# A change to a kernel

A Trainium2 kernel in raw Bass for eight cores. Each change is traced through the code before it is run; then its result is given, and at the end why.

## The inputs

From the reference program:

~~~python
D_MODEL = 1024
BATCH = 8
SEQ = 2048
DEPTH = 1
N_HEADS_A = 8
HEAD_DIM_A = 64
V_DIM_A = 2 * HEAD_DIM_A
QK_WIDTH = N_HEADS_A * 2 * HEAD_DIM_A
ATTN_WIDTH = N_HEADS_A * V_DIM_A
Q_BLOCK = 128
N_GROUPS_B = 8
CHUNK = 128
GMLP_WIDTH = 1024
GROUP_DIM_B = GMLP_WIDTH // N_GROUPS_B
N_BUCKETS = 32
MAX_DISTANCE = 128
D_FF = 2816
N_SUBLAYERS = 3
N_BRANCHES = 2
EPS = 1e-6
COL_Q = 0
COL_K = COL_Q + QK_WIDTH
COL_V = COL_K + QK_WIDTH
COL_U = COL_V + ATTN_WIDTH
COL_GV = COL_U + GMLP_WIDTH
COL_GATE = COL_GV + GMLP_WIDTH
IN_COLS = COL_GATE + N_BRANCHES * D_MODEL
kernel_name = "hybrid_diffattn_gmlp_macaron_adaln"
def setup_inputs(seed: int = 0) -> dict:
    key = jax.random.key(seed)
    ks = jax.random.split(key, 32)
    f32 = jnp.float32
    L, D = DEPTH, D_MODEL
    def nrm(k, shape, fan_in):
        return jax.random.normal(k, shape, f32) * (fan_in ** -0.5)
    def gain(k, shape):
        return 1.0 + 0.05 * jax.random.normal(k, shape, f32)
    return {
        "x": jax.random.normal(ks[0], (BATCH, SEQ, D), f32),
        "c": jax.random.normal(ks[1], (BATCH, D), f32),
        "w_ada": nrm(ks[2], (L, D, N_SUBLAYERS * 3 * D), D) * 0.5,
        "b_ada": 0.02 * jax.random.normal(ks[3], (L, N_SUBLAYERS * 3 * D), f32),
        "w_ffn1_gate": nrm(ks[4], (L, D, D_FF), D),
        "w_ffn1_up": nrm(ks[5], (L, D, D_FF), D),
        "w_ffn1_down": nrm(ks[6], (L, D_FF, D), D_FF),
        "w_in": nrm(ks[7], (L, D, IN_COLS), D),
        "q_norm_g": gain(ks[8], (L, HEAD_DIM_A)),
        "k_norm_g": gain(ks[9], (L, HEAD_DIM_A)),
        "lam_q1": 0.1 * jax.random.normal(ks[10], (L, HEAD_DIM_A), f32),
        "lam_k1": 0.1 * jax.random.normal(ks[11], (L, HEAD_DIM_A), f32),
        "lam_q2": 0.1 * jax.random.normal(ks[12], (L, HEAD_DIM_A), f32),
        "lam_k2": 0.1 * jax.random.normal(ks[13], (L, HEAD_DIM_A), f32),
        "subln_g": gain(ks[14], (L, V_DIM_A)),
        "rel_bias_table": 0.5 * jax.random.normal(ks[15], (N_BUCKETS, N_HEADS_A), f32),
        "gmlp_ln_g": gain(ks[16], (L, GMLP_WIDTH)),
        "gmlp_ln_b": 0.02 * jax.random.normal(ks[17], (L, GMLP_WIDTH), f32),
        "w_spatial": nrm(ks[18], (L, N_GROUPS_B, CHUNK, CHUNK), CHUNK),
        "b_spatial": 1.0 + 0.05 * jax.random.normal(ks[19], (L, N_GROUPS_B, CHUNK), f32),
        "w_a_proj": nrm(ks[20], (L, ATTN_WIDTH, D), ATTN_WIDTH),
        "w_b_proj": nrm(ks[21], (L, GMLP_WIDTH, D), GMLP_WIDTH),
        "w_o": nrm(ks[22], (L, D, D), D),
        "w_ffn2_gate": nrm(ks[23], (L, D, D_FF), D),
        "w_ffn2_up": nrm(ks[24], (L, D, D_FF), D),
        "w_ffn2_down": nrm(ks[25], (L, D_FF, D), D_FF),
    }
~~~

## The kernel

This version passes the check below. Parts that the changes do not touch are left out, as marked.

~~~python
import math
import numpy as np
from contextlib import ExitStack
import concourse.bass as bass
import concourse.mybir as mybir
from concourse.bass_utils import run_bass_kernel_spmd
F32 = mybir.dt.float32
BF16 = mybir.dt.bfloat16
U8 = mybir.dt.uint8
AF = mybir.ActivationFunctionType
ALU = mybir.AluOpType
D = 1024
S = 2048
DFF = 2816
NCH = 8
NT = 4
TB = 512
H = 8
EPS = 1e-6
COL_Q, COL_K, COL_V, COL_U, COL_GV, COL_GATE = 0, 1024, 2048, 3072, 4096, 5120
SLOT = 6144
NSLOT = 3
NFG = 11
LAM_INIT = 0.8 - 0.6 * math.exp(-0.3 * 0)
A_BADA = 0
A_GQ = 72
A_GK = 73
A_GSUB = 74
A_LAM = 75
A_ID = A_LAM + 256
A_GSB = A_ID + 128
NA = A_GSB + 128
B_TRI = 0
B_WST = 128
B_LNG = B_WST + 1024
B_LNB = B_LNG + 8
B_BS = B_LNB + 8
NB = B_BS + 1024
def _pk(W, c0, c1):
    n = c1 - c0
    return np.ascontiguousarray(W[:, c0:c1].reshape(8, 128, n).transpose(1, 0, 2).reshape(128, 8 * n))
Q_PLAN = {3: [("u", 0), ("b", 0), ("att", 0), ("att", 2), ("att", 4), ("att", 6), ("a", 2)],
# ... lines 43 to 45 left out
def slice_list():
    order = [("ada", k) for k in range(18)] + [("ffn1", g) for g in range(NFG)]
    order += [(k, i) for k in ("u", "gv") for i in range(2)] + [("b", i) for i in range(4)]
    order += [("att", h) for h in range(H)] + [("a", i) for i in range(4)] + [("wo", i) for i in range(2)]
    return order + [("ffn2", g) for g in range(NFG)]
def slice_size(kind):
    return {"ada": 4096, "ffn1": 6144, "ffn2": 6144, "att": 3072}.get(kind, 4096)
# ... lines 53 to 83 left out
        parts.append(a.astype(np.float32, copy=False))
    return np.ascontiguousarray(np.concatenate(parts, axis=1))
def rel_bucket_np(n):
    n = np.asarray(n)
    max_exact = 16
    nf = np.maximum(n, 1).astype(np.float32)
    large = max_exact + (np.log(nf / np.float32(max_exact)) / np.float32(math.log(128 / max_exact))
                         * np.float32(32 - max_exact)).astype(np.int32)
    large = np.minimum(large, 31)
    return np.where(n < max_exact, n, large)
def build_consts(inp):
    cA = np.zeros((128, NA), np.float32)
    cA[:, A_BADA:A_BADA + 72] = inp["b_ada"][0].reshape(72, 128).T
    cA[:, A_GQ] = np.tile(inp["q_norm_g"][0], 2)
    cA[:, A_GK] = np.tile(inp["k_norm_g"][0], 2)
# ... lines 99 to 118 left out
def slice_offsets():
    offs, o = {}, 0
    for key in slice_list():
        offs[key] = o
        o += slice_size(key[0])
    return offs, o
Q_ORDER = (7, 0, 6, 1, 5, 2, 4, 3)
UNITS = (("q", 3), ("k", 0), ("k", 1), ("k", 2), ("k", 3), ("q", 0), ("q", 2), ("q", 1))
UNIT_RANK = {("q", 3): 1, ("q", 0): 2, ("q", 2): 3, ("q", 1): 4, ("k", 0): 1, ("k", 1): 2, ("k", 2): 3, ("k", 3): 4}
MM_TURNS = (0, 8, 9, 16, 18, 24, 27, 32)
NRM_TURNS = (3, 11, 12, 19, 21, 27, 30, 35)
V_TURNS = (4, 14, 22, 29)
T0 = -20
LAG_T = 6
def attention_steps():
    return [(h, Qb, jp) for h in range(H) for Qb in Q_ORDER for jp in range(Qb + 1)]
def attention_fill():
    fill = {}
    for u in range(8):
        fill.setdefault(T0 + 2 * u, []).append(("mm", 0, u))
        fill.setdefault(T0 + 2 * u + 3, []).append(("nrm", 0, u))
    for u in range(4):
        fill.setdefault(T0 + 1 + 4 * u, []).append(("v", 0, u))
    for h in range(1, H):
        for kind, turns in (("mm", MM_TURNS), ("nrm", NRM_TURNS), ("v", V_TURNS)):
            for u, t in enumerate(turns):
                fill.setdefault(36 * (h - 1) + t, []).append((kind, h, u))
    return fill
def ring_table(order, banks):
    bank, before = {}, {}
    for n, key in enumerate(order):
        bank[key] = banks[n % len(banks)]
        before[key] = order[n - len(banks)] if n >= len(banks) else None
    return bank, before
def ffn1_steps():
    out = [("sq", 0), ("sum", 0), ("rs", 0), ("sq", 1), ("sum", 1), ("rs", 1)]
    out += [("ada", k) for k in range(4)] + [("nt", 0), ("G", 0, 0), ("G", 0, 1), ("nt", 1)]
    out += [("sq", 2), ("sum", 2), ("rs", 2), ("G", 1, 0), ("G", 1, 1), ("nt", 2)]
    out += [("sq", 3), ("sum", 3), ("rs", 3), ("G", 2, 0), ("G", 2, 1), ("nt", 3), ("G", 3, 0), ("G", 3, 1)]
    out += [("ada", 4), ("ada", 5)]
    halves = [("D", i, p) for i in range(44) for p in range(2)]
    at = 0
    def down():
        nonlocal at
        key = halves[at]
        out.append(key)
        at += 1
        i, p = key[1:]
        if p == 1 and 7 <= i <= 40 and (i - 7) % 3 == 0:
            out.append(("ada", 6 + (i - 7) // 3))
        if p == 1 and i >= 40:
            if i > 40:
                out.append(("sum", 4 + i - 41))
                out.append(("rs", 4 + i - 41))
            if i > 41:
                out.append(("mod", 4 + i - 42))
            if i < 43:
                out.append(("sq", 4 + i - 40))
    down()
    down()
    for i in range(4, 44):
        out.append(("G", i, 0))
        down()
        if i < 8:
            down()
        out.append(("G", i, 1))
        down()
    while at < 88:
        down()
    return out
def ffn2_steps():
    out = [("mod", 9), ("G", 0, 0), ("sqh", 11, 0), ("G", 0, 1), ("sqh", 11, 1)]
    for i in range(44):
        for p in range(2):
            if i < 43:
                out.append(("G", i + 1, p))
            out.append(("D", i, p))
            if (i, p) == (0, 1):
                out += [("sum", 11), ("rs", 11), ("mod", 10)]
            if (i, p) == (1, 0):
                out.append(("mod", 11))
    return out
def ffn_banks(steps):
    ring = []
    for key in steps:
        if key[0] == "D":
            ring += [("down", key[1], 4 * key[2] + d) for d in range(4)]
        elif key[0] in ("sum", "ada"):
            ring.append(key)
    return ring_table(ring, (4, 5, 6, 7))
# ... lines 209 to 216 left out
        for half in range(2):
# ... lines 218 to 241 left out
def last_steps(NS):
    out = []
    for n in range(8):
        out.append(("turn", NS + n))
        if n % 2 == 0:
            out.append(("ag", n // 2))
    for n in range(32):
        out.append(("ay", n))
        if n + 4 < 32:
            out.append(("ag", n + 4))
    return out
def build_program():
    nc = bass.Bass("TRN2", target_bir_lowering=False)
    offs, WTOT = slice_offsets()
    steps = attention_steps()
    NS = len(steps)
# ... lines 258 to 267 left out
    F_STEPS = (ffn1_steps(), ffn2_steps())
    G_STEPS = gmlp_steps()
    A_STEPS = last_steps(NS)
# ... lines 271 to 277 left out
    xT_d = nc.dram_tensor("xT", [D, S], F32, kind="ExternalInput").ap()
    cv_d = nc.dram_tensor("cv", [128, 8], F32, kind="ExternalInput").ap()
    cA_d = nc.dram_tensor("cA", [128, NA], F32, kind="ExternalInput").ap()
    cB_d = nc.dram_tensor("cB", [128, NB], F32, kind="ExternalInput").ap()
    cC_d = nc.dram_tensor("cC", [32, 264], F32, kind="ExternalInput").ap()
    wb_d = nc.dram_tensor("wblob", [128, WTOT], F32, kind="ExternalInput").ap()
    out_d = nc.dram_tensor("outT", [D, S], F32, kind="ExternalOutput").ap()
    scr_h = nc.dram_tensor("ebscr", [8, 384], BF16, kind="Internal")
    xs_d = nc.dram_tensor("xspill", [NT, 128, 8 * TB], F32, kind="Internal").ap()
    xT_v = xT_d.rearrange("(c p) t -> p c t", p=128)
    out_v = out_d.rearrange("(c p) t -> p c t", p=128)
    with ExitStack() as st:
        def sem(name):
            return st.enter_context(nc.semaphore(name))
        ARENA = 212000
        arena = st.enter_context(nc.sbuf_tensor("arena", [128, ARENA], U8))
        psum = st.enter_context(nc.psum_tensor("psum", [128, 8, 512], F32))
        def view(off, dtype, n):
            nb = n * (4 if dtype == F32 else 2)
            assert off % 4 == 0 and off + nb <= ARENA, (off, nb)
            return arena[:, off:off + nb].bitcast(dtype)
        class Room:
            def __init__(self, at, end):
                self.at, self.end = at, end
            def take(self, dtype, n):
                v = view(self.at, dtype, n)
                self.at += ((n * (4 if dtype == F32 else 2) + 3) // 4) * 4
                assert self.at <= self.end, (self.at, self.end)
                return v
        X_OFF, H_OFF, W_OFF = 0, 65536, 98304
        C_OFF = W_OFF + 36864
        P_OFF = C_OFF + 9216
        U_OFF = P_OFF + 32768
        xb = [view(X_OFF + T * 16384, F32, 8 * TB).rearrange("p (c t) -> p c t", c=8) for T in range(NT)]
        hb = [view(H_OFF + T * 8192, BF16, 8 * TB).rearrange("p (c t) -> p c t", c=8) for T in range(NT)]
        def h_tok(kc, t0, n):
            return hb[t0 // TB][:, kc, t0 % TB:t0 % TB + n]
        fslot = [view(W_OFF + i * 12288, BF16, 6144) for i in range(3)]
        qslot = [view(W_OFF + i * 8192, BF16, 4096) for i in range(4)]
        ada_w = [view((H_OFF if k < 4 else P_OFF) + 8192 * (k % 4), BF16, 4096) for k in range(18)]
# ... lines 318 to 342 left out
            def __init__(self, at):
                r = Room(at, at + 32768)
                self.sq = [r.take(BF16, TB) for _ in range(8)]
                self.tmp = [r.take(F32, TB) for _ in range(2)]
                self.rs = [r.take(F32, TB) for _ in range(4)]
                self.sg = [r.take(F32, TB) for _ in range(2)]
                self.hid = [r.take(BF16, 2 * TB).rearrange("p (j t) -> p j t", j=2) for _ in range(4)]
        fr = [FfnRoom(U_OFF), FfnRoom(P_OFF)]
        norm_room = [fr[0], fr[0], fr[1]]
        norm_sh = [modT[:, 0:8], modT[:, 24:32], modT[:, 48:56]]
        norm_sc = [der[:, 0:8], der[:, 16:24], der[:, 24:32]]
# ... lines 354 to 356 left out
        mbuf = view(U_OFF, BF16, 8 * S).rearrange("p (c t) -> p c t", c=8)
        tbr = [view(U_OFF + 32768, F32, TB), view(W_OFF + 32768, F32, TB), view(W_OFF + 34816, F32, TB)]
        room = Room(X_OFF, X_OFF + 32768)
        cBs = room.take(F32, NB)
        wTm = room.take(BF16, 1024).rearrange("p (g t) -> p g t", g=8)
        gfb = [room.take(F32, 1024) for _ in range(2)]
        vnb = [room.take(BF16, 1024) for _ in range(3)]
        tmpb = [room.take(F32, TB) for _ in range(2)]
        stb = [room.take(F32, 18) for _ in range(3)]
        tri = cBs[:, B_TRI:B_TRI + 128]
# ... lines 367 to 373 left out
        VW = 130
# ... lines 375 to 380 left out
        rcb = [room.take(F32, 8) for _ in range(4)]
        ssb = [room.take(F32, 8) for _ in range(4)]
        junkb = [room.take(F32, 128) for _ in range(2)]
        qfb = [room.take(F32, TB) for _ in range(4)]
        room.at = max(room.at, X_OFF + 49152)
        psqb = [room.take(BF16, TB) for _ in range(3)]
        plrb = [room.take(F32, TB) for _ in range(3)]
        room = Room(X_OFF + 49152, H_OFF)
        tga = [room.take(F32, TB) for _ in range(4)]
        tya = [room.take(F32, TB) for _ in range(2)]
        s_const = sem("const_loaded")
        s_x = [sem("x_loaded%d" % T) for T in range(NT)]
        s_adaw = [sem("ada_slot_loaded%d" % i) for i in range(4)]
        s_wf = [sem("ffn_slot_loaded%d" % i) for i in range(3)]
        s_wd0 = sem("first_down_loaded")
        s_wq = [sem("slot_loaded%d" % i) for i in range(4)]
        s_set = sem("constants_set")
        s_lam = sem("lambda_steps")
        s_lexp = sem("lambda_exps")
        s_silc = sem("silu_of_c")
        s_ebm = sem("bias_row_mm")
        s_ebx = sem("bias_row_exp")
        s_ebw = sem("bias_row_stored")
        s_eb = sem("bias_tile_loaded")
        s_ada = sem("ada_mm")
        s_mod = sem("mod_added")
        s_der = sem("mod_derived")
        s_sq = sem("norm_squares")
        s_sum = sem("norm_sums")
        s_ln = sem("norm_logs")
        s_rs = sem("norm_rs")
        s_nt = sem("first_norm_scaled")
        s_h1 = sem("first_h_written")
        s_nx = sem("norm_scaled")
        s_h = sem("h_written")
        s_gate = [sem("gate_mm%d" % f) for f in range(2)]
        s_up = [sem("up_mm%d" % f) for f in range(2)]
# ... lines 418 to 420 left out
        s_res = [sem("residual%d" % f) for f in range(2)]
        s_xs = [sem("x_parked%d" % T) for T in range(NT)]
        s_xr = [sem("x_back%d" % T) for T in range(NT)]
        s_cB = sem("gmlp_consts_loaded")
        s_wm = sem("spatial_masked")
# ... lines 426 to 477 left out
        def q_loaded(key):
            slot, n = q_place[key]
            return s_wq[slot], 16 * (n + 1)
        def q_slot(key):
            return qslot[q_place[key][0]]
        def f_slot(f, g):
            return (g + 2 * f) % 3
        def f_loaded(f, g):
            return s_wf[f_slot(f, g)], 16 * ((0, (4, 4, 3)[f_slot(f, g)])[f] + g // 3 + 1)
        def w8(ap, n):
            return ap.rearrange("p (k n) -> p k n", k=n)
        def qk_done(n):
            h, u = divmod(n, 8)
            what, T = UNITS[u]
            return (s_qn if what == "q" else s_kn), 4 * h + UNIT_RANK[UNITS[u]]
        def sp_program(sp):
            sp.dma_start(out=cA[:], in_=cA_d).then_inc(s_const, 16)
            sp.dma_start(out=cvs[:], in_=cv_d).then_inc(s_const, 16)
            sp.dma_start(out=cC[0:32, :], in_=cC_d).then_inc(s_const, 16)
            for T in range(NT):
                if T == 2:
                    sp.wait_ge(s_adaw[3], 16)
                sp.dma_start(out=xb[T], in_=xT_v[:, :, T * TB:(T + 1) * TB]).then_inc(s_x[T], 16)
            sp.wait_ge(s_ebx, 1)
            sp.dma_start(out=scr_h.ap(), in_=ebrow[0:8, :]).then_inc(s_ebw, 16)
            sp.wait_ge(s_ebw, 16)
            for k in range(128):
                sp.dma_start(out=EB2[k:k + 1, :, :],
                             in_=bass.AP(scr_h, 127 - k, [[0, 1], [384, 8], [1, 256]])).then_inc(s_eb, 16)
            for T in range(NT):
                sp.wait_ge(s_res[0], 8 * (40 + T) + 8)
                sp.dma_start(out=xs_d[T], in_=view(X_OFF + T * 16384, F32, 8 * TB)).then_inc(s_xs[T], 16)
            sp.wait_ge(s_nx, 16)
            sp.wait_ge(s_sq, 48)
            sp.wait_ge(s_xs[0], 16)
            sp.wait_ge(s_xs[1], 16)
            sp.dma_start(out=cBs[:], in_=cB_d).then_inc(s_cB, 16)
            sp.wait_ge(s_a, 64)
            for T in range(NT):
                sp.wait_ge(s_xs[T], 16)
                if T == 3:
                    sp.wait_ge(s_m, 32)
                sp.dma_start(out=view(X_OFF + T * 16384, F32, 8 * TB), in_=xs_d[T]).then_inc(s_xr[T], 16)
            for T in range(NT):
                for d in range(NCH):
                    sp.wait_ge(s_res[1], 8 * (40 + T) + d + 1)
                    sp.dma_start(out=out_v[:, d, T * TB:(T + 1) * TB], in_=xb[T][:, d, :]).then_inc(s_out, 16)
            sp.wait_ge(s_out, 16 * 32)
        def pool_ada(pool, k):
            if k >= 8:
                pool.wait_ge(s_ada, k - 3)
            pool.dma_start(out=ada_w[k][:], in_=wb_d[:, offs[("ada", k)]:offs[("ada", k)] + 4096]).then_inc(s_adaw[k % 4], 16)
        def pool_ffn(pool, f, g):
            o = offs[(("ffn1", "ffn2")[f], g)]
            sl, sm = fslot[f_slot(f, g)], s_wf[f_slot(f, g)]
            if (f, g) == (0, 0):
                pool.dma_start(out=sl[:, 0:4096], in_=wb_d[:, o:o + 4096]).then_inc(sm, 16)
                return
            if g >= 3:
                pool.wait_ge(s_down[f], 32 * (g - 2))
            pool.dma_start(out=sl[:], in_=wb_d[:, o:o + 6144]).then_inc(sm, 16)
        def pool_q(pool, key):
            n = slice_size(key[0])
            pool.dma_start(out=q_slot(key)[:, 0:n], in_=wb_d[:, offs[key]:offs[key] + n]).then_inc(q_loaded(key)[0], 16)
        def pool_norm(pool, N):
            k, T = divmod(N, 4)
            ro = norm_room[k]
            pool.wait_ge(s_rs, N + 1)
            for c in range(NCH):
                n = 8 * (N - 4) + c
                if n >= 2:
                    pool.wait_ge(s_h, n - 1)
                pool.tensor_tensor(ro.tmp[n % 2][:], xb[T][:, c, :], ro.rs[N % 4][:], ALU.mult).then_inc(s_nx, 1)
        def pool_ln(pool, tt):
            sta = stb[tt % 3]
            if tt >= 3:
                pool.wait_ge(s_vn, tt - 2)
            pool.wait_ge(s_lr, tt + 1)
            pool.tensor_scalar(sta[:, 16:17], sta[:, 12:13], sta[:, 15:16], -1.0, ALU.mult, ALU.mult).then_inc(s_lb, 1)
        def pool_turn(pool, t):
            for kind, h, u in fill.get(t - 2, []):
                if kind == "nrm" and UNITS[u][0] == "k":
                    n = 8 * h + u
                    T = UNITS[u][1]
                    pool.wait_ge(s_plr, n + 1)
                    if h >= 2:
                        pool.wait_ge(s_S, 36 * (h - 1))
                    pool.tensor_tensor(kTs[h % 2][:, T * TB:(T + 1) * TB], qfb[n % 4][:], plrb[n % 3][:],
                                       ALU.mult).then_inc(s_kn, 1)
            for kind, h, u in fill.get(t, []):
                if kind == "mm":
                    n = 8 * h + u
                    pool.wait_ge(s_qf, n + 1)
                    if n >= 3:
                        pool.wait_ge(s_pst, n - 2)
                    pool.tensor_tensor(psqb[n % 3][:], qfb[n % 4][:], qfb[n % 4][:], ALU.mult).then_inc(s_psq, 1)
            if t - 2 in block_of:
                q = block_of[t - 2]
                pool.wait_ge(s_od, 2 * q + 2)
                pool.tensor_tensor(ogb[q % 3][:], odb[q % 3][:], gsb2, ALU.mult).then_inc(s_og, 1)
            if t - 4 in block_of:
                q = block_of[t - 4]
                rs = ssb[q % 4][:, 4:6]
                pool.wait_ge(s_or, q + 1)
                pool.wait_ge(s_og, q + 1)
                if q >= 4:
                    pool.wait_ge(s_tr, q - 3)
                pool.tensor_tensor(onb[q % 4][:], ogb[q % 3][:],
                                   bass.AP(rs.tensor, rs.offset, [list(rs.ap[0]), [1, 2], [0, 128]]),
                                   ALU.mult).then_inc(s_on, 1)
            if t >= 0 and t % 36 == 0 and 2 <= t // 36 + 2 < H:
                h = t // 36 + 2
                pool.wait_ge(s_vm, 4 * (h - 1))
                pool.wait_ge(s_qkm, 8 * (h - 1))
                pool_q(pool, ("att", h))
            if t == 2:
                pool_q(pool, ("a", 0))
                pool_q(pool, ("a", 1))
            if t == 216:
                pool.wait_ge(s_vm, 28)
                pool.wait_ge(s_qkm, 56)
                pool_q(pool, ("a", 2))
            if t == 252:
                pool.wait_ge(s_vm, 32)
                pool.wait_ge(s_qkm, 64)
                pool_q(pool, ("a", 3))
        def pool_program(pool):
            for k in range(4):
                pool_ada(pool, k)
            pool_ffn(pool, 0, 0)
            pool.wait_ge(s_x[2], 16)
            o = offs[("ffn1", 0)]
            pool.dma_start(out=fslot[0][:, 4096:6144], in_=wb_d[:, o + 4096:o + 6144]).then_inc(s_wd0, 16)
            pool_ada(pool, 4)
            pool_ada(pool, 5)
            pool_ffn(pool, 0, 1)
            pool_ada(pool, 6)
            pool_ffn(pool, 0, 2)
            pool_ada(pool, 7)
            for g in range(3, NFG):
                pool_ffn(pool, 0, g)
                pool_ada(pool, g + 5)
            pool_ada(pool, 16)
            pool_ada(pool, 17)
            pool.wait_ge(s_down[0], 32 * 9)
            pool_q(pool, ("u", 0))
            pool.wait_ge(s_down[0], 32 * 10)
            pool_q(pool, ("u", 1))
            pool_norm(pool, 4)
            pool_norm(pool, 5)
            pool.wait_ge(s_down[0], 32 * 11)
            pool_q(pool, ("gv", 0))
            pool_q(pool, ("gv", 1))
            pool_norm(pool, 6)
            for key in G_STEPS:
                if key[0] == "rs":
                    pool_norm(pool, 7)
                elif key[0] == "gv" and key[2] == 1:
                    pool_ln(pool, key[1])
                    if key[1] == 11:
# ... lines 638 to 680 left out
        def pe_norm(pe, N, bank):
            ro = norm_room[N // 4]
            for c in range(NCH):
                pe.wait_ge(s_sq, 8 * N + c + 1)
                mm = pe.matmul(psum[:, bank, :], ones_b[:], ro.sq[c][:], start=(c == 0), stop=(c == NCH - 1))
            mm.then_inc(s_sum, 1)
        def pe_ring_free(pe, f, key):
            old = fbefore[f][key]
            if old is None:
                if f == 0:
                    pe.wait_ge(s_ebx, 1)
                else:
                    pe.wait_ge(s_xo, 32)
            elif old[0] == "down":
                pe.wait_ge(s_res[f], 8 * old[1] + old[2] + 1)
            elif old[0] == "ada":
                pe.wait_ge(s_mod, old[1] + 1)
            else:
                pe.wait_ge(s_ln, old[1] + 1)
        def pe_ada(pe, k):
            key = ("ada", k)
            w = w8(ada_w[k][:], 8)
            bank = fbank[0][key]
            pe.wait_ge(s_adaw[k % 4], 16 * (k // 4 + 1))
            if k == 0:
                pe.wait_ge(s_silc, 1)
            pe_ring_free(pe, 0, key)
            for sub in range(4):
                for kc in range(NCH):
                    mm = pe.matmul(psum[:, bank, sub:sub + 1], w[:, kc, sub * 128:(sub + 1) * 128],
                                   sc_bf[:, kc:kc + 1], start=(kc == 0), stop=(kc == NCH - 1))
            mm.then_inc(s_ada, 1)
        def pe_gate_up(pe, f, i, j):
            g, T = divmod(i, 4)
            sl = fslot[f_slot(f, g)]
            wg, wu = w8(sl[:, 0:2048], 8), w8(sl[:, 2048:4096], 8)
            if T == 0 and j == 0:
                pe.wait_ge(*f_loaded(f, g))
            if g == 0 and j == 0:
                if f == 0:
                    pe.wait_ge(s_h1, 8 * (T + 1))
                else:
                    pe.wait_ge(s_h, 32 + 8 * (T + 1))
            if i > 0:
                pe.wait_ge(s_silu[f], 2 * (i - 1) + j + 1)
            elif f == 1:
                pe.wait_ge(s_tg, 32)
                pe.wait_ge(s_ln, 11)
            for kc in range(NCH):
                mm = pe.matmul(psum[:, j, :], wg[:, kc, j * 128:(j + 1) * 128], hb[T][:, kc, :],
                               start=(kc == 0), stop=(kc == NCH - 1))
            mm.then_inc(s_gate[f], 1)
            if i > 0:
                pe.wait_ge(s_hid[f], 2 * (i - 1) + j + 1)
            for kc in range(NCH):
                mm = pe.matmul(psum[:, 2 + j, :], wu[:, kc, j * 128:(j + 1) * 128], hb[T][:, kc, :],
                               start=(kc == 0), stop=(kc == NCH - 1))
            mm.then_inc(s_up[f], 1)
        def pe_down(pe, f, i, part):
            wd = w8(fslot[f_slot(f, i // 4)][:, 4096:6144], 2)
            hid = fr[f].hid[i % 4]
            if (f, i, part) == (0, 0, 0):
# ... lines 743 to 751 left out
        def pe_ffn(pe, f):
            for key in F_STEPS[f]:
                if key[0] == "sum":
                    pe_ring_free(pe, f, key)
                    pe_norm(pe, key[1], fbank[f][key])
                elif key[0] == "ada":
                    pe_ada(pe, key[1])
                elif key[0] == "G":
                    pe_gate_up(pe, f, key[1], key[2])
                elif key[0] == "D":
                    pe_down(pe, f, key[1], key[2])
        def pe_u(pe, n):
# ... lines 764 to 768 left out
            if c == 0:
                pe.wait_ge(s_h, 8 * (T + 1))
            if n >= 2:
                pe.wait_ge(s_u, n - 1)
# ... lines 773 to 777 left out
            mm.then_inc(s_um, 1)
        def pe_gv(pe, tt, half):
            n = 2 * tt + half
            key = ("gv", half)
# ... lines 782 to 784 left out
            if tt % 4 == 0:
                pe.wait_ge(s_h, 8 * (tt // 4 + 1))
            if n >= 2:
                pe.wait_ge(s_gv, n - 1)
# ... lines 789 to 856 left out
        def pe_pbank_free(pe, key):
            old = pbefore[key]
            if old is None:
                return
            if old[0] == "mm":
                pe.wait_ge(s_qf, 8 * old[1] + old[2] + 1)
            elif old[0] == "nrm":
                pe.wait_ge(s_pln, 8 * old[1] + old[2] + 1)
            elif old[0] == "v":
                pe.wait_ge(s_v, 4 * old[1] + old[2] + 1)
            else:
                pe.wait_ge(s_a, old[1] + 1)
# ... lines 869 to 988 left out
        def pe_out(pe):
            for n in range(32):
# ... lines 991 to 1000 left out
                for kc in range(NCH):
                    mm = pe.matmul(psum[:, 4 + n % 4, :], w[:, kc, (d % 4) * 128:(d % 4 + 1) * 128],
                                   mbuf[:, kc, T * TB:(T + 1) * TB], start=(kc == 0), stop=(kc == NCH - 1))
                mm.then_inc(s_o, 1)
                if d == 7 and T > 0:
                    pe.wait_ge(s_tg, 32)
                    pe.wait_ge(s_ln, 7 + T)
                    pe_norm(pe, 7 + T, 0)
        def pe_program(pe):
            pe.wait_ge(s_const, 48)
            pe.matmul(psum[0:8, 7, 0:256], cC[0:32, 0:8], cC[0:32, 8:264], start=True, stop=True).then_inc(s_ebm, 1)
            pe.wait_ge(s_set, 3)
            pe_ffn(pe, 0)
            pe_gmlp(pe)
            for t in range(NS):
                pe_turn(pe, t)
            pe_last(pe)
            pe_out(pe)
            pe_ffn(pe, 1)
        def act_squares(act, N, cs):
            k, T = divmod(N, 4)
            ro = norm_room[k]
            if cs[0] == 0:
                if k == 0:
                    act.wait_ge(s_x[T], 16)
                elif k == 1:
                    act.wait_ge(s_res[0], 8 * (40 + T) + 8)
                else:
                    act.wait_ge(s_xo, 8 * T + 8)
                    if T == 0:
                        act.wait_ge(s_ya, 32)
                if N > 0:
                    act.wait_ge(s_sum, N)
            for c in cs:
                act.activation(ro.sq[c][:], xb[T][:, c, :], AF.Square).then_inc(s_sq, 1)
        def act_rs(act, N, bank):
            ro = norm_room[N // 4]
            rs = ro.rs[N % 4]
            act.wait_ge(s_sum, N + 1)
            if 4 <= N < 8:
                act.wait_ge(s_nt, 8 * (N - 3))
            act.activation(rs[:], psum[:, bank, :], AF.Ln, bias=EPS, scale=1.0 / D).then_inc(s_ln, 1)
            act.wait_ge(s_ln, N + 1)
            act.activation(rs[:], rs[:], AF.Exp, scale=-0.5).then_inc(s_rs, 1)
        def act_h(act, T):
            ro, sh = norm_room[0], norm_sh[0]
            act.wait_ge(s_der, 1)
            act.wait_ge(s_ada, 4)
            for c in range(NCH):
                n = 8 * T + c
                act.wait_ge(s_nt, n + 1)
                act.activation(hb[T][:, c, :], ro.tmp[n % 2][:], AF.Identity, bias=sh[:, c:c + 1]).then_inc(s_h1, 1)
        def act_ffn(act, f):
            for key in F_STEPS[f]:
                if key[0] == "sq":
                    act_squares(act, key[1], range(8))
                elif key[0] == "sqh":
                    act_squares(act, key[1], range(4 * key[2], 4 * key[2] + 4))
                elif key[0] == "rs":
                    act_rs(act, key[1], fbank[f][("sum", key[1])])
                elif key[0] == "nt":
                    act_h(act, key[1])
                elif key[0] == "G":
                    n = 2 * key[1] + key[2]
                    act.wait_ge(s_gate[f], n + 1)
                    if n >= 2:
                        act.wait_ge(s_hid[f], n - 1)
                    act.activation(fr[f].sg[key[2]][:], psum[:, key[2], :], AF.Silu).then_inc(s_silu[f], 1)
        def act_gmlp(act):
            act.wait_ge(s_ada, 18)
            for key in G_STEPS:
                if key[0] == "u":
                    n = key[1]
                    T, c = divmod(n, 8)
                    act.wait_ge(s_um, n + 1)
                    act.activation(gu[:, c, T * TB:(T + 1) * TB], psum[:, n % 2, :], AF.Gelu).then_inc(s_u, 1)
                elif key[0] == "sq7":
                    act_squares(act, 7, range(key[1], key[1] + 1))
                elif key[0] == "rs":
                    act_rs(act, 7, 6)
                elif key[0] == "gv":
                    tt, half = key[1:]
                    n = 2 * tt + half
                    act.wait_ge(s_gvm, n + 1)
                    if tt == 0:
                        act.wait_ge(s_cB, 16)
                    if half == 0 and tt >= 2:
                        act.wait_ge(s_vn, tt - 1)
                        act.wait_ge(s_ba, tt - 1)
                    act.activation(gfb[tt % 2][:, half * 512:(half + 1) * 512], psum[:, 4 + half, :],
                                   AF.Gelu).then_inc(s_gv, 1)
                elif key[0] == "nv":
# ... lines 1093 to 1160 left out
        def act_out(act):
            for T in range(NT):
                if T > 0:
                    act_rs(act, 7 + T, 0)
                if T < 3:
                    act_squares(act, 8 + T, range(8))
# ... lines 1167 to 1181 left out
        def dve_mod(dve, k):
            dve.wait_ge(s_ada, k + 1)
            dve.tensor_tensor(modT[:, 4 * k:4 * k + 4], psum[:, fbank[0][("ada", k)], 0:4],
                              cA[:, A_BADA + 4 * k:A_BADA + 4 * k + 4], ALU.add).then_inc(s_mod, 1)
            if k == 3:
                dve.wait_ge(s_mod, 4)
                dve.tensor_scalar(der[:, 0:8], modT[:, 8:16], 1.0, None, ALU.add).then_inc(s_der, 1)
            elif k == 5:
                dve.wait_ge(s_mod, 6)
                dve.tensor_scalar(der[:, 8:16], modT[:, 16:24], 0.5, None, ALU.mult).then_inc(s_der, 1)
            elif k == 11:
                dve.wait_ge(s_mod, 12)
                dve.tensor_scalar(der[:, 16:24], modT[:, 32:40], 1.0, None, ALU.add).then_inc(s_der, 1)
                dve.tensor_scalar(der[:, 40:48], modT[:, 40:48], 0.5, None, ALU.mult).then_inc(s_der, 1)
            elif k == 17:
                dve.wait_ge(s_mod, 18)
                dve.tensor_scalar(der[:, 24:32], modT[:, 56:64], 1.0, None, ALU.add).then_inc(s_der, 1)
                dve.tensor_scalar(der[:, 32:40], modT[:, 64:72], 0.5, None, ALU.mult).then_inc(s_der, 1)
        def dve_first_norm(dve, T):
            ro, sc = norm_room[0], norm_sc[0]
            dve.wait_ge(s_rs, T + 1)
            dve.wait_ge(s_der, 1)
            for c in range(NCH):
                n = 8 * T + c
                if n >= 2:
                    dve.wait_ge(s_h1, n - 1)
                dve.scalar_tensor_tensor(ro.tmp[n % 2][:], xb[T][:, c, :], sc[:, c:c + 1], ro.rs[T][:],
                                         ALU.mult, ALU.mult).then_inc(s_nt, 1)
        def dve_norm(dve, N):
            k, T = divmod(N, 4)
            ro, sc, sh = norm_room[k], norm_sc[k], norm_sh[k]
            dve.wait_ge(s_der, (1, 3, 5)[k])
            if k == 1:
                dve.wait_ge(s_up[0], 2 * (40 + T) + 2)
            else:
                dve.wait_ge(s_ga, 32)
            for c in range(NCH):
                n = 8 * (N - 4) + c
                dve.wait_ge(s_nx, n + 1)
                dve.tensor_scalar(hb[T][:, c, :], ro.tmp[n % 2][:], sc[:, c:c + 1], sh[:, c:c + 1],
                                  ALU.mult, ALU.add).then_inc(s_h, 1)
        def dve_hid(dve, f, i, j):
            ro = fr[f]
            n = 2 * i + j
            dve.wait_ge(s_silu[f], n + 1)
            dve.wait_ge(s_up[f], n + 1)
            if f == 0 and n == 0:
                dve.wait_ge(s_ebw, 16)
            if i >= 4 and j == 0:
                dve.wait_ge(s_down[f], 8 * (i - 3))
            dve.tensor_tensor(ro.hid[i % 4][:, j, :], ro.sg[j][:], psum[:, 2 + j, :], ALU.mult).then_inc(s_hid[f], 1)
        def dve_residual(dve, f, i, part):
            T = i % 4
            if f == 0 and i < 4 and part == 0:
                dve.wait_ge(s_x[T], 16)
                dve.wait_ge(s_der, 2)
            for d in range(4 * part, 4 * part + 4):
                dve.wait_ge(s_down[f], 8 * i + d + 1)
                if i >= 4 and d == 0:
                    dve.wait_ge(s_res[f], 8 * (i - 3))
                dve.scalar_tensor_tensor(xb[T][:, d, :], psum[:, fbank[f][("down", i, d)], :], ffn_hg[f][:, d:d + 1],
                                         xb[T][:, d, :], ALU.mult, ALU.add).then_inc(s_res[f], 1)
        def dve_ffn(dve, f):
            for key in F_STEPS[f]:
                if key[0] == "ada":
                    dve_mod(dve, key[1])
                elif key[0] == "nt":
                    dve_first_norm(dve, key[1])
                elif key[0] == "mod":
                    dve_norm(dve, key[1])
                elif key[0] == "G":
                    dve_hid(dve, f, key[1], key[2])
                elif key[0] == "D":
                    dve_residual(dve, f, key[1], key[2])
        def dve_spatial(dve, tt):
            for fi in range(2):
                n = 2 * tt + fi
                dve.wait_ge(s_f, n + 1)
                if n >= 2:
                    dve.wait_ge(s_gu, n - 1)
                for gg in range(4):
                    g = 4 * fi + gg
                    dve.scalar_tensor_tensor(tmpb[fi][:, gg * 128:(gg + 1) * 128],
                                             psum[:, 6 + fi, gg * 128:(gg + 1) * 128], lng_c[:, g:g + 1],
                                             bs_bc[:, g * 128:(g + 1) * 128], ALU.mult, ALU.add).then_inc(s_fs, 1)
                dve.wait_ge(s_fs, 4 * (n + 1))
                dve.wait_ge(s_u, 8 * (tt // 4) + 8)
                part = gu[:, 4 * fi:4 * fi + 4, tt * 128:(tt + 1) * 128]
                dve.tensor_tensor(part, part, tmpb[fi][:].rearrange("p (g t) -> p g t", g=4),
                                  ALU.mult).then_inc(s_gu, 1)
        def dve_gmlp(dve):
            for key in G_STEPS:
                if key[0] == "mod":
                    dve_norm(dve, key[1])
                elif key[0] == "mask":
                    dve.wait_ge(s_cB, 16)
                    for g in range(8):
                        dve.tensor_tensor(wTm[:, g, :], wst[:, g, :], tri, ALU.mult).then_inc(s_wm, 1)
                elif key[0] == "bsm":
                    for half in range(2):
                        dve.wait_ge(s_bsm, half + 1)
                        for gg in range(4):
                            g = 4 * half + gg
                            part = bs_bc[:, g * 128:(g + 1) * 128]
                            dve.scalar_tensor_tensor(part, psum[:, 6 + half, gg * 128:(gg + 1) * 128],
                                                     lnb_c[:, g:g + 1], part, ALU.mult, ALU.add).then_inc(s_bg, 1)
                    dve.wait_ge(s_bg, 8)
                elif key[0] == "gv":
                    tt, half = key[1:]
                    sta = stb[tt % 3]
                    dve.wait_ge(s_gv, 2 * tt + half + 1)
                    if half == 0 and tt >= 3:
                        dve.wait_ge(s_vn, tt - 2)
                    dve.bn_stats(sta[:, half * 6:(half + 1) * 6],
                                 gfb[tt % 2][:, half * 512:(half + 1) * 512]).then_inc(s_bn, 1)
                    if half == 1:
                        dve.wait_ge(s_bn, 2 * tt + 2)
# ... lines 1299 to 1301 left out
                elif key[0] == "b":
# ... lines 1303 to 1306 left out
                    if n == 0:
                        dve.wait_ge(s_sum, 8)
                        dve.wait_ge(s_down[0], 352)
                    dve.scalar_tensor_tensor(mbuf[:, 2 * i + dd, T * TB:(T + 1) * TB], tbr[n % 3][:], 1.0,
                                             psum[:, n % 2, :], ALU.add, ALU.mult).then_inc(s_mb, 1)
                elif key[0] == "turn":
                    if key[1] == T0:
# ... lines 1314 to 1322 left out
        def dve_bias(dve, s):
            h, Qb, jp = steps[s]
            if Qb - jp > 1:
                return
            dve.wait_ge(s_E, s + 1)
            for c0, w0, wd in ((0, 0, 256), (256, 0, 128)) if jp == Qb else ((256, 128, 128),):
                a = EB2[:, h, w0:w0 + wd]
                bias = bass.AP(a.tensor, a.offset, [list(a.ap[0]), [0, 2], list(a.ap[1])])
                part = Eb[s % 4][:, :, c0:c0 + wd]
                dve.tensor_tensor(part, part, bias, ALU.mult).then_inc(s_fix, 1)
        def dve_block(dve, q):
            rc = rcb[q % 4]
            dve.reciprocal(rc[:, 0:4].rearrange("p (s m) -> p s m", s=2),
                           psum[:, 4:6, 128:258:129]).then_inc(s_rc, 1)
            dve.wait_ge(s_rc, q + 1)
            dve.tensor_scalar(rc[:, 4:6], rc[:, 1:4:2], neg_lam, None, ALU.mult).then_inc(s_rn, 1)
            dve.wait_ge(s_rn, q + 1)
            for sub in range(2):
                n = 2 * q + sub
                dve.tensor_scalar(tb_[n % 4][:], psum[:, 4 + sub, 129:257], rc[:, 4 + sub:5 + sub], None,
                                  ALU.mult).then_inc(s_t2, 1)
            if q >= 3:
                dve.wait_ge(s_og, q - 2)
            for sub in range(2):
                n = 2 * q + sub
                dve.wait_ge(s_t2, n + 1)
                dve.scalar_tensor_tensor(odb[q % 3][:, sub, :], psum[:, 4 + sub, 0:128],
                                         rc[:, 2 * sub:2 * sub + 1], tb_[n % 4][:],
                                         ALU.mult, ALU.add).then_inc(s_od, 1)
        def dve_turn(dve, t):
            if 0 <= t + 1 < NS:
# ... lines 1354 to 1368 left out
            for kind, h, u in fill.get(t - 2, []):
                if kind == "nrm" and UNITS[u][0] == "q":
                    n = 8 * h + u
                    T = UNITS[u][1]
# ... lines 1373 to 1375 left out
                    dve.scalar_tensor_tensor(qTs[h % 2][:, T * TB:(T + 1) * TB], qfb[n % 4][:], gqk[:, 0:1],
                                             plrb[n % 3][:], ALU.mult, ALU.mult).then_inc(s_qn, 1)
            for key in fill.get(t, []):
                kind, h, u = key
# ... lines 1380 to 1399 left out
        def dve_last(dve):
            for key in A_STEPS:
                if key[0] == "turn":
                    dve_turn(dve, key[1])
                elif key[0] == "ay":
# ... lines 1405 to 1411 left out
                    dve.scalar_tensor_tensor(tya[n % 2][:], tga[n % 4][:], 1.0, psum[:, 4 + n % 2, :],
                                             ALU.add, ALU.mult).then_inc(s_my, 1)
                    dve.wait_ge(s_my, n + 1)
                    dve.tensor_tensor(part, tya[n % 2][:], part, ALU.add).then_inc(s_m, 1)
        def dve_out(dve):
            for n in range(32):
                T, d = divmod(n, 8)
                dve.wait_ge(s_o, n + 1)
                if d == 0:
                    dve.wait_ge(s_xr[T], 16)
                dve.scalar_tensor_tensor(xb[T][:, d, :], psum[:, 4 + n % 4, :], g1h[:, d:d + 1], xb[T][:, d, :],
                                         ALU.mult, ALU.add).then_inc(s_xo, 1)
                if n == 23:
                    dve_norm(dve, 8)
        def dve_program(dve):
# ... lines 1427 to 1435 left out
            dve.tensor_scalar(gsb[:], cA[:, A_GSB:A_GSB + 128], 1.0 - LAM_INIT, None, ALU.mult)
            dve.tensor_tensor(lamtmp[:, 0:64], lv[:, 0:64], lv[:, 64:128], ALU.mult).then_inc(s_lam, 1)
            dve.tensor_tensor(lamtmp[:, 64:128], lv[:, 128:192], lv[:, 192:256], ALU.mult).then_inc(s_lam, 1)
            dve.wait_ge(s_lam, 2)
            dve.reduce_sum(lamw[:, 0:1], lamtmp[:, 0:64], mybir.AxisListType.X).then_inc(s_lam, 1)
# ... lines 1441 to 1459 left out
_CACHE = {}
# ... lines 1461 to 1477 left out
~~~

## The check

Each version is built for the chip and then run in the instruction-level simulator with its race detector on. The run must end, and the outputs must be finite and agree with the reference within bounds. A version can fail by a data race, a semaphore race, a deadlock, NaN or inf, wrong values, a read of memory that it has not written, or a refusal by the build. The simulator fills memory that was never written with NaN and refuses most reads of bytes that still belong to an earlier tile.

## Change 1, to the kernel above

~~~diff
--- before.py
+++ after.py
@@ -151,10 +151,17 @@
         before[key] = order[n - len(banks)] if n >= len(banks) else None
     return bank, before
 def ffn1_steps():
-    out = [("sq", 0), ("sum", 0), ("rs", 0), ("sq", 1), ("sum", 1), ("rs", 1)]
-    out += [("ada", k) for k in range(4)] + [("nt", 0), ("G", 0, 0), ("G", 0, 1), ("nt", 1)]
-    out += [("sq", 2), ("sum", 2), ("rs", 2), ("G", 1, 0), ("G", 1, 1), ("nt", 2)]
-    out += [("sq", 3), ("sum", 3), ("rs", 3), ("G", 2, 0), ("G", 2, 1), ("nt", 3), ("G", 3, 0), ("G", 3, 1)]
+    out = []
+    for N in range(3):
+        out += [("sq", N), ("sum", N), ("rs", N)]
+    out += [("ada", k) for k in range(4)] + [("nt", 0, 0), ("nt", 0, 1)]
+    for T in range(4):
+        for p in range(2):
+            if T < 3:
+                out.append(("nt", T + 1, p))
+            out.append(("G", T, p))
+        if T == 1:
+            out += [("sq3", 3), ("sum", 3), ("rs", 3)]
     out += [("ada", 4), ("ada", 5)]
     halves = [("D", i, p) for i in range(44) for p in range(2)]
     at = 0
@@ -494,13 +501,10 @@
             sp.dma_start(out=cA[:], in_=cA_d).then_inc(s_const, 16)
             sp.dma_start(out=cvs[:], in_=cv_d).then_inc(s_const, 16)
             sp.dma_start(out=cC[0:32, :], in_=cC_d).then_inc(s_const, 16)
-            for T in range(NT):
-                if T == 2:
-                    sp.wait_ge(s_adaw[3], 16)
-                sp.dma_start(out=xb[T], in_=xT_v[:, :, T * TB:(T + 1) * TB]).then_inc(s_x[T], 16)
             sp.wait_ge(s_ebx, 1)
             sp.dma_start(out=scr_h.ap(), in_=ebrow[0:8, :]).then_inc(s_ebw, 16)
             sp.wait_ge(s_ebw, 16)
+            sp.wait_ge(s_adaw[1], 32)
             for k in range(128):
                 sp.dma_start(out=EB2[k:k + 1, :, :],
                              in_=bass.AP(scr_h, 127 - k, [[0, 1], [384, 8], [1, 256]])).then_inc(s_eb, 16)
@@ -523,6 +527,13 @@
                     sp.wait_ge(s_res[1], 8 * (40 + T) + d + 1)
                     sp.dma_start(out=out_v[:, d, T * TB:(T + 1) * TB], in_=xb[T][:, d, :]).then_inc(s_out, 16)
             sp.wait_ge(s_out, 16 * 32)
+        def pool_x(pool, T):
+            pool.dma_start(out=xb[T], in_=xT_v[:, :, T * TB:(T + 1) * TB]).then_inc(s_x[T], 16)
+        def pool_squares(pool, T):
+            pool.wait_ge(s_x[T], 16)
+            pool.wait_ge(s_sum, T)
+            for c in range(NCH):
+                pool.tensor_tensor(norm_room[0].sq[c][:], xb[T][:, c, :], xb[T][:, c, :], ALU.mult).then_inc(s_sq, 1)
         def pool_ada(pool, k):
             if k >= 8:
                 pool.wait_ge(s_ada, k - 3)
@@ -602,10 +613,12 @@
                 pool.wait_ge(s_qkm, 64)
                 pool_q(pool, ("a", 3))
         def pool_program(pool):
+            for T in range(3):
+                pool_x(pool, T)
             for k in range(4):
                 pool_ada(pool, k)
             pool_ffn(pool, 0, 0)
-            pool.wait_ge(s_x[2], 16)
+            pool_x(pool, 3)
             o = offs[("ffn1", 0)]
             pool.dma_start(out=fslot[0][:, 4096:6144], in_=wb_d[:, o + 4096:o + 6144]).then_inc(s_wd0, 16)
             pool_ada(pool, 4)
@@ -614,6 +627,7 @@
             pool_ada(pool, 6)
             pool_ffn(pool, 0, 2)
             pool_ada(pool, 7)
+            pool_squares(pool, 3)
             for g in range(3, NFG):
                 pool_ffn(pool, 0, g)
                 pool_ada(pool, g + 5)
@@ -716,17 +730,16 @@
             wg, wu = w8(sl[:, 0:2048], 8), w8(sl[:, 2048:4096], 8)
             if T == 0 and j == 0:
                 pe.wait_ge(*f_loaded(f, g))
-            if g == 0 and j == 0:
-                if f == 0:
-                    pe.wait_ge(s_h1, 8 * (T + 1))
-                else:
-                    pe.wait_ge(s_h, 32 + 8 * (T + 1))
+            if f == 1 and g == 0 and j == 0:
+                pe.wait_ge(s_h, 32 + 8 * (T + 1))
             if i > 0:
                 pe.wait_ge(s_silu[f], 2 * (i - 1) + j + 1)
             elif f == 1:
                 pe.wait_ge(s_tg, 32)
                 pe.wait_ge(s_ln, 11)
             for kc in range(NCH):
+                if f == 0 and g == 0 and j == 0:
+                    pe.wait_ge(s_h1, 8 * T + kc + 1)
                 mm = pe.matmul(psum[:, j, :], wg[:, kc, j * 128:(j + 1) * 128], hb[T][:, kc, :],
                                start=(kc == 0), stop=(kc == NCH - 1))
             mm.then_inc(s_gate[f], 1)
@@ -1042,11 +1055,11 @@
             act.activation(rs[:], psum[:, bank, :], AF.Ln, bias=EPS, scale=1.0 / D).then_inc(s_ln, 1)
             act.wait_ge(s_ln, N + 1)
             act.activation(rs[:], rs[:], AF.Exp, scale=-0.5).then_inc(s_rs, 1)
-        def act_h(act, T):
+        def act_h(act, T, half):
             ro, sh = norm_room[0], norm_sh[0]
             act.wait_ge(s_der, 1)
             act.wait_ge(s_ada, 4)
-            for c in range(NCH):
+            for c in range(4 * half, 4 * half + 4):
                 n = 8 * T + c
                 act.wait_ge(s_nt, n + 1)
                 act.activation(hb[T][:, c, :], ro.tmp[n % 2][:], AF.Identity, bias=sh[:, c:c + 1]).then_inc(s_h1, 1)
@@ -1059,7 +1072,7 @@
                 elif key[0] == "rs":
                     act_rs(act, key[1], fbank[f][("sum", key[1])])
                 elif key[0] == "nt":
-                    act_h(act, key[1])
+                    act_h(act, key[1], key[2])
                 elif key[0] == "G":
                     n = 2 * key[1] + key[2]
                     act.wait_ge(s_gate[f], n + 1)
@@ -1197,11 +1210,11 @@
                 dve.wait_ge(s_mod, 18)
                 dve.tensor_scalar(der[:, 24:32], modT[:, 56:64], 1.0, None, ALU.add).then_inc(s_der, 1)
                 dve.tensor_scalar(der[:, 32:40], modT[:, 64:72], 0.5, None, ALU.mult).then_inc(s_der, 1)
-        def dve_first_norm(dve, T):
+        def dve_first_norm(dve, T, half):
             ro, sc = norm_room[0], norm_sc[0]
             dve.wait_ge(s_rs, T + 1)
             dve.wait_ge(s_der, 1)
-            for c in range(NCH):
+            for c in range(4 * half, 4 * half + 4):
                 n = 8 * T + c
                 if n >= 2:
                     dve.wait_ge(s_h1, n - 1)
@@ -1246,7 +1259,7 @@
                 if key[0] == "ada":
                     dve_mod(dve, key[1])
                 elif key[0] == "nt":
-                    dve_first_norm(dve, key[1])
+                    dve_first_norm(dve, key[1], key[2])
                 elif key[0] == "mod":
                     dve_norm(dve, key[1])
                 elif key[0] == "G":
~~~

### Trace

1. Hunks in order.
- `ffn1_steps`: norms 0 to 2 run first. `nt` is split into halves and interleaved with `G`. Norm 3's squares are named `"sq3"`. This alters PSUM ring 4–7.
- `sp_program`: the x loads and the wait on `s_adaw[3]` go. A wait `s_adaw[1] >= 32` comes before the EB2 loads.
- New `pool_x` and `pool_squares` write `xb`/`s_x` and `sq`/`s_sq`.
- `pool_program`: `pool_x` 0–2 come first, `pool_x` 3 replaces the wait on `s_x[2]`, and `pool_squares(3)` follows ada 7.
- `pe_gate_up`: the wait on `s_h1` moves into the kc loop.
- `act_h`, `dve_first_norm` and their two callers take a half.

2. PSUM ring. `ffn_banks` collects only D, sum and ada. The new order is sum0, sum1, sum2, ada0, ada1, ada2, ada3, sum3, ada4, ada5, then the downs. The old one also had ten entries before the first down, so every later bank is unchanged, including the literal bank in `act_rs(act, 7, 6)`.
- sum0–2 and ada0 take banks 4, 5, 6, 7 with `old` None, and wait `s_ebx >= 1`. That covers the bias-row matmul in bank 7.
- ada1–3 wait `s_ln >= 1, 2, 3`. Those come from rs0–2, which ACT runs before any `nt`.
- sum3 (bank 7) follows ada0 and waits `s_mod >= 1`.
- ada4 and ada5 wait `s_mod >= 2` and `3`.
- The first downs wait `s_mod >= 4`, `s_ln >= 4`, `s_mod >= 5` and `s_mod >= 6`. DVE adds ada4 and ada5 before its first D, so each can be met.

3. Does `"sq3"` lose its squares? `act_ffn` matches `"sq"` and `"sqh"`, not `"sq3"`, so ACT does none. `pool_squares(pool, 3)` writes all eight `sq` tiles and adds 8 to `s_sq`. Total stays 32 before norm 4. Data written: x·x in bf16, as `AF.Square` gave. Pool reads SBUF float32 and writes SBUF bf16, touching no PSUM. The operands are legal.

4. `s_sq` now has two incrementing engines. Can Pool's increments satisfy an earlier wait meant for ACT's? Pool first waits `s_sum >= 3`. PE's third sum follows its waits through `s_sq >= 24`, so all 24 ACT increments are in. In the other direction, `act_squares` for N=4 waits `s_sum >= 4`, and PE reached that only after `s_sq >= 32`. The two sets never overlap. The same waits order the `sq` bytes: Pool overwrites norm 2's squares after PE read them, and ACT overwrites Pool's after sum3. SP's `s_sq >= 48` keeps its meaning.

5. x arrival. `pool_x(T)` adds 16 to `s_x[T]` once each. ACT waits `s_x[T]` for T=0..2 and Pool waits `s_x[3]`. For T=3, DVE's `dve_first_norm` waits `s_rs >= 4`, which comes from ACT after `s_sum >= 4`, after PE's `s_sq >= 32`, after Pool's wait. `dve_residual` also waits `s_x[T]` itself. No bytes in the X region have an earlier printed user, so loading tiles 2 and 3 without the `s_adaw[3]` wait exposes nothing printed. A plain float32 copy is legal from the Pool queue. Each load has 128 × 8 runs of 2 KiB, about 1,024 descriptor pairs over 16 engines. That is not an extreme pattern for the scratch.

6. The removed Pool wait on `s_x[2]` stood before the load of `fslot[0][:, 4096:6144]`. That region is disjoint from columns 0:4096, has its own `s_wd0`, and nobody has used it yet. It was pacing only.

7. SP's new wait: `s_adaw[1]` gets 16 from ada1 and 16 from ada5. Neither has a Pool wait before it, so 32 arrives. ada9 would give 48 and is issued only after `s_ada >= 6`, by which time PE has consumed ada5. Both must have landed to give 32 then. `dve_hid`'s `s_ebw >= 16` depends on the store before this wait, so no cycle forms there.

8. Interleave, by hand.
- ACT after rs2: nt(0,0), nt(0,1), nt(1,0), silu 0, nt(1,1), silu 1, nt(2,0), silu 2, nt(2,1), silu 3, rs3, nt(3,0), silu 4, nt(3,1), silu 5, silu 6, silu 7. DVE has the same order with hid for silu.
- `tmp` ring: n=0 and 1 are free. n=8 (tile 1) waits `s_h1 >= 7`. n=31 waits `s_h1 >= 30`. ACT produces one per `s_nt`, so the two step together.
- PE G(0,0) waits `s_h1` 1..8, from nt(0,*), which both engines run before any G. silu 0 then waits gate 1; hid 0 waits silu 1 and up 1.
- PE G(1,0) needs `s_h1` 9..16 from nt(1,*). nt(1,1) sits after hid 0, whose inputs come from G(0,0). It resolves. G(1,1) needs silu 2 and hid 2, both already reachable.
- PE sum3 follows G(1,1). Pool's squares need only `s_sum >= 3` and the x3 load. Its earlier DMAs through ada7 have no wait since k < 8. rs3 follows on ACT and nt(3,0) after it.
- G(3,0) needs `s_h1` 25..32, given by nt(3,0) and nt(3,1), both before G(2,1) on both engines.
No cycle appears.

9. The kc-loop wait: `s_h1 >= 8T + kc + 1` precedes the read of `hb[T][:, kc, :]`, and ACT increments in c order. For j=1 all eight waits have already passed on PE. Writes into `hb`, which overlays ada_w 0–3, remain behind `act.wait_ge(s_ada, 4)`.

10. Earlier ACT writes: previously sq2/rs2 came after nt(1), hence after hid 0's `s_ebw` wait. Now `sq` and `rs[2]` may be written before the bias row is stored. Does `ebrow` lie there? Its definition is left out. The printed guard sits at `n == 0` before writing `hid[0]`, and norms 0 and 1 already wrote `sq` unguarded. No printed line puts `ebrow` in `rs[2]`.

11. Forecast: no fault follows from the printed lines. The riskiest access is Pool's write of norm 3's `sq` with the shared `s_sq`, closed by `pool.wait_ge(s_sum, T)` before it and by ACT's `s_sum >= 4` after it. The remaining doubt is the unseen placement of `ebrow`. The version is expected to pass.

Verdict before the run: it passes the check (chance of passing: 86 in 100).

### Result

The version failed with a semaphore race.

~~~text
SemaphoreRace: PE (I-100) waits for semaphore $105 ada_slot_loaded0 >= 16, which can be met by Pool (I-23643) (incremented it to 16) and also by Pool (I-23650) (incremented it to 32): on hardware the wait may pass after either.
~~~

## Trying a fix

PE's wait is the one for ada0 in `pe_ada`: `s_adaw[0] >= 16`. The message names ada0's load as Pool I-23643 (to 16) and ada4's as I-23650 (to 32). `pool_ada` waits only from k = 8, so ada4 is issued unheld. Each DMA's 16 is a sum over engines, and a fast engine's share of ada4 can fill in for a slow engine's share of ada0. Removing `pool.wait_ge(s_x[2], 16)` set this off: SP issued x2 only after `s_adaw[3] >= 16`, so that wait kept ada4 behind the first four loads. Ada5, ada6 and ada7 have the same slip on slots 1 to 3. A repair can order each second load after its slot's first; a wait in `pool_ada` on the slot's own semaphore does so directly and leaves the x loads free.

~~~diff
--- before.py
+++ after.py
@@ -536,4 +536,6 @@
                 pool.tensor_tensor(norm_room[0].sq[c][:], xb[T][:, c, :], xb[T][:, c, :], ALU.mult).then_inc(s_sq, 1)
         def pool_ada(pool, k):
+            if 4 <= k < 8:
+                pool.wait_ge(s_adaw[k % 4], 16)
             if k >= 8:
                 pool.wait_ge(s_ada, k - 3)
~~~

Each of ada4 to ada7 is now issued after the 16 counted from ada0 to ada3, so its increment is ordered behind those PE's wait counts. From ada8 on, `s_ada` already holds the reuse. The new waits depend only on loads Pool issued earlier and add no cycle. The remaining risk is a hidden fault: the unprinted place of `ebrow` against the earlier `sq` and `rs[2]` writes, or the two producers of `s_sq`. That risk looks modest. Chance of passing: 87 in 100.

The patched version passed the check.

The run confirms that the four waits in `pool_ada` remove the race and the check found no other fault behind it; the patched version was not run on a chip. The patch cures the fault. It gives up overlap: Pool now halts before ada4 to ada7, and the `fslot` loads and `pool_squares(pool, 3)` queued behind them are held too. A separate semaphore for each of the first eight loads would be another place to mend.

## Why change 1 failed

The rule comes from the Trainium skill's DMA page: when two DMAs in flight share a semaphore, early engine completions of the later one can fill the earlier one's count. A chip could therefore read part of `ada_w[0]` stale (not run).

Before the change, SP's `sp.wait_ge(s_adaw[3], 16)` before loading `xb[2]`, and Pool's wait for that load, protected these lines. Ada3 is queued behind ada0 to ada2, and its increments are strongly ordered writes, so its full count put theirs in place first. The change deleted both waits.

The trace in hindsight. Step 6 went wrong. It took up the removed `pool.wait_ge(s_x[2], 16)`, looked only at the next load, its bytes `fslot[0][:, 4096:6144]` and its own `s_wd0`, and concluded "It was pacing only". Step 5 likewise cleared the removed `sp.wait_ge(s_adaw[3], 16)` by asking only about the X region. Neither step joined the two waits into one chain.

Step 7 came nearest: it noted that ada1 and ada5 both add 16 to `s_adaw[1]` and that neither has a Pool wait before it. It then tested only SP's wait for 32. The other reader, `pe.wait_ge(s_adaw[k % 4], 16 * (k // 4 + 1))`, asks for 16 when k is 0 to 3, and was never checked. Step 8 even used the `k < 8` exemption as proof of progress. Setting `if k >= 8` beside `k % 4` would have shown four unguarded pairs: 0/4, 1/5, 2/6 and 3/7, all in printed lines. So step 11 is wrong too where it says that no fault follows from the printed lines. The ring count in step 2 and the `s_sq` argument in step 4 hold on recount, and the patched version passed with both unchanged.

To carry over. When a change removes a wait on a queue that issues DMAs, list every DMA that the wait held back, directly or through another queue's wait, and that shares a semaphore with an earlier one. Check that each wait for the lower count still has something that holds the later DMA back until the earlier one has landed or that wait has passed.
